# A change to a kernel

A Trainium2 kernel in raw Bass. Each change is traced through the code before it is run; then its result is given, and at the end why.

## The inputs

From the reference program:

~~~python
D_MODEL = 2048
BATCH = 1
SEQ = 256
DEPTH = 1
CHUNK = 64
HEAD_DIM = 64
N_Q_HEADS = 16
N_KV_HEADS = 4
Q_PER_KV = N_Q_HEADS // N_KV_HEADS
ATTN_WINDOW = 128
WIN_CHUNKS = ATTN_WINDOW // CHUNK
ATTN_WIDTH = N_Q_HEADS * HEAD_DIM
KV_WIDTH = N_KV_HEADS * HEAD_DIM
SGU_BLOCK = 128
SGU_GROUPS = 8
SGU_GROUP_DIM = 128
SGU_WIDTH = SGU_GROUPS * SGU_GROUP_DIM
SGU_OFFSET = ATTN_WIDTH + 2 * KV_WIDTH
IN_WIDTH = SGU_OFFSET + 2 * SGU_WIDTH
N_BRANCHES = 2
N_GROUPS = 4
EXPERTS_PER_GROUP = 8
N_EXPERTS = N_GROUPS * EXPERTS_PER_GROUP
TOP_K_IN_GROUP = 2
EXPERT_FF = 256
NORM_EPS = 1e-6
NEG_INF = -1e30
kernel_name = "hybrid_swa_sink_sgu_hmoe_block"
_drawn_inputs = setup_inputs
def setup_inputs(seed: int = 0) -> dict:
    key = jax.random.key(seed)
    ks = jax.random.split(key, 24)
    f32 = jnp.float32
    L, D = DEPTH, D_MODEL
    def nrm(k, shape, scale):
        return jax.random.normal(k, shape, f32) * scale
    return {
        "x": nrm(ks[0], (BATCH, SEQ, D), 1.0),
        "norm_mix_g": 1.0 + nrm(ks[1], (L, D), 0.02),
        "w_in": nrm(ks[2], (L, D, IN_WIDTH), D ** -0.5),
        "b_in": nrm(ks[3], (L, IN_WIDTH), 0.01),
        "attn_sinks": nrm(ks[4], (L, N_Q_HEADS), 0.5),
        "norm_v_g": 1.0 + nrm(ks[5], (L, SGU_WIDTH), 0.02),
        "w_spatial": nrm(ks[6], (L, SGU_GROUPS, SGU_BLOCK, SGU_BLOCK), SGU_BLOCK ** -0.5),
        "b_spatial": 1.0 + nrm(ks[7], (L, SGU_GROUPS, SGU_BLOCK), 0.1),
        "w_gate": nrm(ks[8], (L, D, N_BRANCHES * D), D ** -0.5),
        "b_gate": nrm(ks[9], (L, N_BRANCHES * D), 0.01),
        "w_branch_a": nrm(ks[10], (L, ATTN_WIDTH, D), ATTN_WIDTH ** -0.5),
        "w_branch_b": nrm(ks[11], (L, SGU_WIDTH, D), SGU_WIDTH ** -0.5),
        "w_out": nrm(ks[12], (L, D, D), D ** -0.5),
        "norm_ffn_g": 1.0 + nrm(ks[13], (L, D), 0.02),
        "w_router_group": nrm(ks[14], (L, D, N_GROUPS), D ** -0.5),
        "b_router_group": nrm(ks[15], (L, N_GROUPS), 0.01),
        "w_router_expert": nrm(ks[16], (L, D, N_EXPERTS), D ** -0.5),
        "b_router_expert": nrm(ks[17], (L, N_EXPERTS), 0.01),
        "w_e_gate": nrm(ks[18], (L, N_EXPERTS, D, EXPERT_FF), D ** -0.5),
        "w_e_up": nrm(ks[19], (L, N_EXPERTS, D, EXPERT_FF), D ** -0.5),
        "w_e_down": nrm(ks[20], (L, N_EXPERTS, EXPERT_FF, D), EXPERT_FF ** -0.5),
        "norm_final_g": 1.0 + nrm(ks[21], (D,), 0.02),
    }
def setup_inputs(seed=0):
    import zlib
    import numpy as np
    out = dict(_drawn_inputs(seed))
    spreads = {}
    factors = {'attn_sinks': 8.0,
     'b_gate': 7.261,
     'b_router_group': 43.125,
     'norm_final_g': 7.633,
     'b_in': 3.54,
     'norm_v_g': 3.661,
     'b_router_expert': 3.764}
    for name, (base, spread) in spreads.items():
        noise = np.random.default_rng([zlib.crc32(name.encode()), seed]).standard_normal(out[name].shape)
        drawn = base * np.exp(spread * noise) if base else spread * noise
        out[name] = __import__('jax').numpy.asarray(drawn.astype(out[name].dtype))
    for name, factor in factors.items():
        out[name] = (out[name] * factor).astype(out[name].dtype)
    return out
~~~

## The kernel

This version passes the check below. Parts that the changes do not touch are left out, as marked.

~~~python
from contextlib import ExitStack
import concourse.bass as bass
from concourse import mybir
F32 = mybir.dt.float32
F32R = mybir.dt.float32r
I32 = mybir.dt.int32
U32 = mybir.dt.uint32
ALU = mybir.AluOpType
ACT = mybir.ActivationFunctionType
AX_X = mybir.AxisListType.X
P = 128
KB = 1024
CHUNK, HEAD, Q_PER_KV = 64, 64, 4
COLS = 512
PIECE = 2048
# ... lines 16 to 22 stand in the diff
    def __init__(self, eng, sem, base=0):
        self.eng, self.sem, self.base, self.n = eng, sem, base, 0
# ... lines 25 to 32 left out
def build_trunk(nc, a, out):
    T, D = a["x"].shape[1], a["x"].shape[2]
    TT, KT = T // P, D // P
# ... lines 36 to 38 left out
    NKV = NH // Q_PER_KV
# ... lines 40 to 46 left out
    EPG = NE // NG
    FF = a["w_e_gate"].shape[3]
    NR = NG + NE
    A1, A2 = 3, IN_W // COLS - 3
    NC = D // COLS
    C_ROUND0 = A1 + A2
    D_ROUND0 = C_ROUND0 + 3 * NC
    DENSE = ROUND * (D_ROUND0 + NC)
    NP = EPG // 2
# ... lines 56 to 58 left out
    with ExitStack() as ctx:
# ... lines 60 to 62 left out
        def at(name, kb, shape, dt=F32):
            nbytes = 4
            for n in shape[1:]:
                nbytes *= n
            assert kb * KB + nbytes <= room, name
            return nc.alloc_sbuf_tensor_at(name, shape, dt, offset=base + int(kb * KB))
        def sem(name):
            return ctx.enter_context(nc.semaphore(name))
        bank = [ctx.enter_context(nc.psum_tensor(f"bank{i}", [P, COLS], F32)) for i in range(8)]
# ... lines 72 to 77 left out
        whi = [at(f"whi{s}", kb, [P, PIECE], F32R) for s, kb in enumerate((16, 24))]
        wlo = [at(f"wlo{s}", kb, [P, PIECE], F32R) for s, kb in enumerate((32, 40))]
# ... lines 80 to 90 stand in the diff
        sq0 = at("sq0", 168, [P, D])
        proj = at("proj", 128, [P, TT, IN_W])
        merged = at("merged", 128, [P, TT, D])
        sga = at("sga", 144, [P, TT, COLS])
# ... lines 95 to 101 left out
        selp = at("selp", 176, [P, TT, NP + 1, CAP], F32R)
        sel = at("sel", 178.5, [P, TT, P])
        selT = at("selT", 179.5, [P, T], F32R)
        p2 = at("p2", 180.5, [P, NP, P])
        hid = at("hid", 182.5, [P, FF])
# ... lines 107 to 113 stand in the diff
        hg_hi = [at(f"hg_hi{t}", 48 + 8 * t, [P, D], F32R) for t in range(TT)]
        hg_lo = [at(f"hg_lo{t}", 128 + 8 * t, [P, D], F32R) for t in range(TT)]
        hgt = at("hgt", 180, [P, COLS])
        xT_f = at("xT_f", 64, [P, KT, P])
        f_gu = at("f_gu", 144, [P, 2, KT, FF])
# ... lines 119 to 128 left out
        before = at("before", 193, [P, P])
# ... lines 130 to 197 left out
        over = rsmall("over", [P, TT, NM])
# ... lines 199 to 205 left out
        cw = at("cw", 197, [P, NP, 16])
        w_left = at("w_left", 198, [P, TT, NG, EPG])
# ... lines 208 to 215 stand in the diff
        hi_made, lo_made, piece_used = sem("hi_made"), sem("lo_made"), sem("piece_used")
# ... lines 217 to 239 left out
        left_made, left_full, ctl_made = sem("left_made"), sem("left_full"), sem("ctl_made")
# ... lines 241 to 249 stand in the diff
        f_hT_made, f_dn_full, f_added, w_left_made = sem("f_hT_made"), sem("f_dn_full"), sem("f_added"), sem("w_left_made")
        scat_full, added = sem("scat_full"), sem("added")
# ... lines 252 to 255 left out
        def await_used(eng, n):
            eng.wait_ge(piece_used, n + (DENSE_PARTS + 1))
        def await_chunk(eng, t, full, n, last_piece):
            if t == 0:
                eng.wait_ge(full, n + 1)
            else:
                await_used(eng, last_piece)
        OUT_BANKS = (2, 3, 4, 5)
# ... lines 264 to 289 stand in the diff
            return w[0].rearrange("(k p) (c n) -> p k c n", p=P, n=COLS)
        w_in_v, w_gate_v, w_out_v = chunked(a["w_in"]), chunked(a["w_gate"]), chunked(a["w_out"])
        w_a_v, w_b_v = chunked(a["w_branch_a"]), chunked(a["w_branch_b"])
        b_in_v = a["b_in"].rearrange("a (c n) -> a c n", n=COLS)
        b_gate_v = a["b_gate"].rearrange("a (c n) -> a c n", n=COLS)
        wg_v = a["w_e_gate"][0].rearrange("e (p k) f -> e p k f", p=P)
        wu_v = a["w_e_up"][0].rearrange("e (p k) f -> e p k f", p=P)
        wd_v = a["w_e_down"][0].rearrange("e (k p) d -> e p k d", p=P)
# ... lines 298 to 300 left out
        def _(sp):
# ... lines 302 to 346 left out
            sp.dma_start(wr[:, :, 0:NG], a["w_router_group"][0].rearrange("(k p) n -> p k n", p=P)).then_inc(wr_in, 16)
# ... lines 348 to 361 stand in the diff
                if n == 1:
                    sp.wait_ge(mT_lo_made, 2 * NC)
                    sp.wait_ge(acc_free, 2 * (A1 + A2 + NC) + 2)
                    sp.wait_ge(gb_free, 2 * NC + 2)
# ... lines 366 to 437 stand in the diff
            more = sp.value_load(ctl[0:1, 0:1], min_val=0, max_val=1)
            with sp.If(more == 1):
                sp.wait_ge(added, 8 * NG)
                for t in range(TT):
                    with sp.Fori(0, NE) as e:
                        sp.wait_ge(f_added, 4 * e + (4 * NE * t + 4))
                        sp.dma_start(f_gu[:, 0, :, :], wg_v[e, :, :, :]).then_inc(f_in, 16)
                        sp.dma_start(f_gu[:, 1, :, :], wu_v[e, :, :, :]).then_inc(f_in, 16)
                        sp.dma_start(f_dn[:], wd_v[e, :, :, :]).then_inc(f_in, 16)
            for u in range(2 * TT):
                t, h = divmod(u, 2)
                cols = slice(h * D // 2, (h + 1) * D // 2)
# ... lines 450 to 472 left out
        def _(act):
# ... lines 474 to 615 left out
            def residual_turned(n):
                for t in range(TT):
                    act.wait_ge(hT_h_full, 2 * n + t + 1)
                    act.activation(hT[:, :, t * P:(t + 1) * P], bank[2 + t][:].rearrange("p (k t) -> p k t", k=4),
                                   ACT.Copy).then_inc(hT_h_made, 1)
            with act.Fori(1, NC) as n:
                dense_hi(n + D_ROUND0, 0)
                dense_hi(n + D_ROUND0, 1)
                for t in range(TT):
                    act.wait_ge(acc_free, 2 * (A1 + A2 + NC) + 2 * n + t + 1)
                    act.wait_ge(hT_h_made, 2 * n)
                    act.activation(h_chunk[:, t, :], resid[:, t, bass.ds(n * COLS - COLS, COLS)],
                                   ACT.Copy).then_inc(h_chunk_made, 1)
                residual_squares(n - 1)
# ... lines 630 to 663 stand in the diff
                act.wait_ge(g_sum_made, EPG * i + j + 1)
                for h in range(2):
                    rows = slice(h * CAP, (h + 1) * CAP)
                    act.activation(s_act[rows, :], g_sum[:], ACT.Silu,
# ... lines 668 to 716 stand in the diff
# ... lines 717 to 745 left out
        def _(dve):
# ... lines 747 to 1014 left out
            with dve.Fori(2, NC) as n:
# ... lines 1016 to 1018 left out
                for k in range(1, ROUND):
# ... lines 1020 to 1031 stand in the diff
            dve.wait_ge(sq_h_made, TT * NC + 1)
            dve.tensor_reduce(ssq[:, 2 * TT:3 * TT], ssq_h[:], AX_X, ALU.add).then_inc(ssq_made, TT)
            inverse_mean(2, D)
# ... lines 1035 to 1097 left out
            def pick_pairs(i):
                for t in range(TT):
                    for r in range(NP + 1):
                        dve.tensor_scalar(selp[:, t, r, :], slot_one[:, 0:CAP],
                                          pos[:, t, bass.ds(NP * i + (NG + r % NP), 1)],
                                          None, ALU.is_equal).then_inc(selp_made, 1)
            def pick(i):
                for t in range(TT):
# ... lines 1106 to 1115 stand in the diff
            order.link(dve.reciprocal(gval[:], gsum[:]))
            dve.wait_ge(ee_made, 1)
            order.link(dve.tensor_scalar(es1[:], ee[:], 1.0, None, ALU.add))
# ... lines 1119 to 1129 left out
            gathered_v(0, 5)
            for t in range(TT):
                n = 2 * TT + t
# ... lines 1133 to 1141 stand in the diff
                dve.tensor_tensor(g_sum[:], bank[j % 2][0:CAP, 0:FF], g_low[:], ALU.add).then_inc(g_sum_made, 1)
            def hidden(i, j):
# ... lines 1144 to 1149 stand in the diff
                src = bank[7][:, 0:16 * NP].rearrange("p (r n) -> p r n", r=NP)
                dve.tensor_copy(cw[0:CAP, :, 0:n], src[0:CAP, :, 0:n]).then_inc(cw_made, 1)
                dve.tensor_copy(cw[CAP:P, 1:NP, 0:n], src[CAP:P, 0:NP - 1, 0:n]).then_inc(cw_made, 1)
                dve.tensor_copy(cw[CAP:P, 0:1, 0:n], src[CAP:P, NP - 1:NP, 0:n]).then_inc(cw_made, 1)
                dve.wait_ge(cw_made, 3 * i + 3)
                for r in range(NP):
                    dve.tensor_scalar(p2[:, r, :], slot_one[:], cw[:, r, bass.ds(i + (EPG + 1), 1)], None,
                                      ALU.is_equal).then_inc(p2_made, 1)
            def find_left():
                dve.wait_ge(left_full, 1)
                order.link(dve.tensor_scalar(ctlf[:], bank[7][:, 256:257], 0.5, None, ALU.is_gt))
                dve.tensor_copy(ctl[:], ctlf[:]).then_inc(ctl_made, 1)
            def output_lo(i):
                for b in range(NC):
                    dve.wait_ge(o_hi_made, 4 * i + b + 1)
                    cols = slice(b * COLS, (b + 1) * COLS)
                    dve.tensor_tensor(o_lo[:, cols], bank[2 + b][:], o_hi[:, cols], ALU.subtract).then_inc(o_lo_made, 1)
            def add(i, units, order):
                for u in units:
                    dst, b, t = order[u]
                    dve.wait_ge(scat_full, 8 * i + u + 1)
                    h = resid[:, t, b * COLS:(b + 1) * COLS]
                    dve.tensor_tensor(h, bank[dst][:], h, ALU.add).then_inc(added, 1)
# ... lines 1173 to 1209 stand in the diff
            def output_rows(t):
                n = 3 * TT + t
                dve.wait_ge(rstd_made, n + 1)
                for h in range(2):
                    cols = slice(h * D // 2, (h + 1) * D // 2)
                    dve.scalar_tensor_tensor(out=y_out[:, t, cols], in0=resid[:, t, cols], scalar=rstd[:, n:n + 1],
                                             in1=gfin[:, cols], op0=ALU.mult, op1=ALU.mult).then_inc(y_made, 1)
# ... lines 1217 to 1253 left out
        def _(pe):
            def three(o, x_hi, x_lo, w_hi, w_lo, start, stop):
                pe.matmul(o, x_hi, w_hi, start=start, stop=False)
                pe.matmul(o, x_lo, w_hi, start=False, stop=False)
                return pe.matmul(o, x_hi, w_lo, start=False, stop=stop)
# ... lines 1259 to 1452 left out
            for t in range(TT):
                pe.wait_ge(acc_free, 2 * (A1 + A2 + NC) + 2 + 2 * (NC - 1) + t + 1)
# ... lines 1455 to 1461 stand in the diff
            pe.matmul(bank[3][:, 0:NM], before[:], member[:, 1, :], start=True, stop=False)
# ... lines 1463 to 1481 stand in the diff
                pe.wait_ge(hid_made, EPG * i + j + 1)
                for f in range(2):
# ... lines 1484 to 1517 stand in the diff
                                       selp[:, t, r:r + 2, :].rearrange("p r s -> p (r s)").bitcast(F32), ca[:, t, :],
                                       start=(t == 0), stop=(t == TT - 1))
                mm.then_inc(cw_full, 1)
            def count_left():
                pe.wait_ge(left_made, 1)
                pe.wait_ge(cw_made, 3)
                pe.matmul(bank[7][:, 256:257], ones[:], left[:, 0:1], start=True, stop=False)
                pe.matmul(bank[7][:, 256:257], ones[:], left[:, 1:2], start=False, stop=True).then_inc(left_full, 1)
            def scatter(i, units, order):
                for u in units:
                    dst, b, t = order[u]
                    cols, tok = slice(b * COLS, (b + 1) * COLS), slice(t * P, (t + 1) * P)
                    pe.wait_ge(o_lo_made, 4 * i + max(b, dst - 2 if dst in OUT_BANKS else 0) + 1)
                    pe.matmul(bank[dst][:], selT[:, tok], o_hi[:, cols], start=True, stop=False)
                    pe.matmul(bank[dst][:], selT[:, tok], o_lo[:, cols], start=False, stop=True).then_inc(scat_full, 1)
            def group_t(i, after_another, another_follows):
# ... lines 1534 to 1558 stand in the diff
                        pe.wait_ge(sel_made, TT * i + TT)
                        if after_another:
                            pe.wait_ge(added, 8 * i)
                        else:
                            pe.wait_ge(ctl_made, 1)
# ... lines 1564 to 1599 stand in the diff
# ... lines 1600 to 1602 left out
            with pe.If(more == 1):
                pe.wait_ge(added, 8 * NG)
                for t in range(TT):
                    if t:
                        pe.wait_ge(f_added, 4 * NE * t + 4)
                    for k4 in range(4):
                        if k4 > 1:
                            pe.wait_ge(f_xT_made, 4 * t + k4 - 1)
                        for k in range(4):
                            cols = slice((4 * k4 + k) * P, (4 * k4 + k + 1) * P)
# ... lines 1613 to 1652 left out
~~~

## The check

Each version is built for the chip and then run in the instruction-level simulator with its race detector on. The run must end, and the outputs must be finite and agree with the reference within bounds. A version can fail by a data race, a semaphore race, a deadlock, NaN or inf, wrong values, a read of memory that it has not written, or a refusal by the build. The simulator fills memory that was never written with NaN and refuses most reads of bytes that still belong to an earlier tile.

## Change 1, to the kernel above

~~~diff
--- before.py
+++ after.py
@@ -16,7 +16,7 @@
 ROUND = 4
 EPS = 1e-6
 DENSE_RAW, DENSE_PARTS = 4, 2
-ROW = 6
+RING = 12
 CAP = 64
 LOWEST = -3.0e38
 class Chain:
@@ -80,11 +80,13 @@
         actT_hi = at("actT_hi", 64, [P, KT, T], F32R)
         actT_lo = at("actT_lo", 80, [P, KT, T], F32R)
         raw = at("raw", 96, [P, DENSE_RAW, PIECE])
-        o_hi = at("o_hi", 112, [P, D], F32R)
-        o_lo = at("o_lo", 120, [P, D], F32R)
-        xe = at("xe", 64, [P, KT, NP, 2, CAP], F32R)
-        slot = [at(f"slot{q}", kb, [P, PIECE]) for q, kb in enumerate((96, 104, 144, 152, 160, 168))]
-        extra = [at(f"extra{n}", kb, [P, PIECE]) for n, kb in enumerate((112, 120))]
+        xe = at("xe", 64, [P, KT, NP, CAP])
+        slot = [at(f"slot{q}", kb, [P, PIECE])
+                for q, kb in enumerate((144, 152, 160, 168, 96, 104, 112, 120, 32, 40, 80, 88))]
+        d_hi = at("d_hi", 16, [P, PIECE], F32R)
+        d_lo = at("d_lo", 24, [P, PIECE], F32R)
+        o_hi = at("o_hi", 16, [P, D], F32R)
+        o_lo = at("o_lo", 24, [P, D], F32R)
         x0 = at("x0", 128, [P, TT, D])
         xs0 = at("xs0", 144, [P, 4 * TT, KT // 4, P])
         g_rows = at("g_rows", 160, [2 * KT, P])
@@ -107,7 +109,9 @@
         s_act = at("s_act", 183.5, [P, FF])
         g_low = at("g_low", 184.5, [CAP, FF])
         g_sum = at("g_sum", 185.5, [CAP, FF])
-        hT_e = at("hT_e", 186.5, [P, 2, P])
+        hT_0 = at("hT_0", 186.5, [P, P])
+        hT_hi = at("hT_hi", 187, [P, P], F32R)
+        hT_lo = at("hT_lo", 187.5, [P, P], F32R)
         gfin = at("gfin", 80, [P, D])
         y_out = at("y_out", 48, [P, TT, D])
         sq2 = at("sq2", 128, [P, D])
@@ -208,8 +212,7 @@
         x_in = [sem(f"x_in{n}") for n in range(2 * TT)]
         g_in, gv_in, wsp_in, bs_in, sink_in = (sem(n) for n in ("g_in", "gv_in", "wsp_in", "bs_in", "sink_in"))
         raw_in = [sem(f"raw_in{s}") for s in range(DENSE_RAW)]
-        slot_in = [sem(f"slot_in{q}") for q in range(ROW)]
-        extra_in = [sem(f"extra_in{n}") for n in range(2)]
+        slot_in = [sem(f"slot_in{q}") for q in range(RING)]
         bias_a_in, bias_b_in = sem("bias_a_in"), sem("bias_b_in")
         resid_in, g2_in, wr_in, br_in, gf_in = (sem(n) for n in ("resid_in", "g2_in", "wr_in", "br_in", "gf_in"))
         out_done = sem("out_done")
@@ -241,9 +244,9 @@
         selp_made, sel_made, selT_full, selT_made = sem("selp_made"), sem("sel_made"), sem("selT_full"), sem("selT_made")
         xe_full, xe_by_act, xe_by_dve = sem("xe_full"), sem("xe_by_act"), sem("xe_by_dve")
         cw_full, cw_made, p2_made = sem("cw_full"), sem("cw_made"), sem("p2_made")
-        e_hi, e_lo, gu_used, d_used = sem("e_hi"), sem("e_lo"), sem("gu_used"), sem("d_used")
+        d_hi_made, d_lo_made, gu_used, d0_used, d1_used = (sem(n) for n in ("d_hi_made", "d_lo_made", "gu_used", "d0_used", "d1_used"))
         g_low_made, g_sum_made, silu_made, hid_made = sem("g_low_made"), sem("g_sum_made"), sem("silu_made"), sem("hid_made")
-        hT_full, hT_made = sem("hT_full"), sem("hT_made")
+        hT_full, hT_made, hT_lo_made = sem("hT_full"), sem("hT_made"), sem("hT_lo_made")
         o_full, o_hi_made, o_lo_made = sem("o_full"), sem("o_hi_made"), sem("o_lo_made")
         f_in, f_xT_full, f_xT_made, f_gu_full = sem("f_in"), sem("f_xT_full"), sem("f_xT_made"), sem("f_gu_full")
         f_silu_made, f_hid_made, f_hT_full = sem("f_silu_made"), sem("f_hid_made"), sem("f_hT_full")
@@ -264,26 +267,17 @@
         SCATTER = [(2, 0, 0), (3, 0, 1), (4, 1, 0), (5, 1, 1), (6, 2, 0), (7, 2, 1), (6, 3, 0), (7, 3, 1)]
         SCATTER_LAST = [(6, 0, 0), (7, 1, 0), (0, 2, 0), (1, 3, 0), (2, 0, 1), (3, 1, 1), (4, 2, 1), (5, 3, 1)]
         def gate_up_at(j, k4):
-            return 2 + k4 if j == 0 else (0, 1, 3, 4)[k4]
+            return k4 if j == 0 else 6 * j - 2 + (0, 1, 3, 4)[k4]
         def down_at(j, f):
-            return (j + 1, (2, 5)[f]) if j + 1 < EPG else (EPG, f)
-        def place(i, j, q):
-            first = isinstance(i, int) and i == 0
-            if first and j == 1 and q in (2, 3):
-                return extra[q - 2], extra_in[q - 2], 16 if q == 2 else 32
-            if q in (0, 1):
-                count = 240 * i + (32 * j if j < EPG else 240)
-            elif q in (2, 5):
-                count = 144 * i + 32 + 16 * j
-            else:
-                count = 256 * i + 32 * (j + 1)
-            if q in (2, 3) and not (first and j == 0):
-                count = count - (16 if q == 2 else 32)
-            return slot[q], slot_in[q], count
-        def hi_count(i, j, k4):
+            return 6 * EPG - 2 + f if j == EPG - 1 else 6 * j + 4 + (2, 5)[f]
+        PIECES = 6 * EPG
+        DOWNS = [down_at(j, f) for j in range(EPG) for f in range(2)]
+        assert PIECES % RING == 0
+        def arrived(i, n):
+            sizes = [16 if m in DOWNS else 32 for m in range(n % RING, PIECES, RING)]
+            return sum(sizes) * i + sum(sizes[:n // RING + 1])
+        def gu_count(i, j, k4):
             return 4 * EPG * i + 4 * j + k4
-        def down_count(i, j, f):
-            return 2 * EPG * i + 2 * j + f
         x_v = a["x"].rearrange("b (t p) d -> p (b t) d", p=P)
         out_v = out.rearrange("b (t p) d -> p (b t) d", p=P)
         def chunked(w):
@@ -348,14 +342,14 @@
             sp.dma_start(wr[:, :, NG:NR], a["w_router_expert"][0].rearrange("(k p) n -> p k n", p=P)).then_inc(wr_in, 16)
             with sp.Fori(1, NC) as n:
                 load_c(n)
-            def load_gate_up(i, j, k4, e):
-                dst, arrived, _ = place(i, j, gate_up_at(j, k4))
+            def load_gate_up(j, k4, e):
+                n = gate_up_at(j, k4) % RING
                 for h in range(2):
-                    sp.dma_start(dst[:, h * KB:(h + 1) * KB].rearrange("p (k f) -> p k f", f=FF),
-                                 (wg_v, wu_v)[h][e + j, :, 4 * k4:4 * k4 + 4, :]).then_inc(arrived, 16)
-            def load_down(i, j, f, e):
-                dst, arrived, _ = place(i, *down_at(j, f))
-                sp.dma_start(dst[:], wd_v[e + j, :, f, :]).then_inc(arrived, 16)
+                    sp.dma_start(slot[n][:, h * KB:(h + 1) * KB].rearrange("p (k f) -> p k f", f=FF),
+                                 (wg_v, wu_v)[h][e + j, :, 4 * k4:4 * k4 + 4, :]).then_inc(slot_in[n], 16)
+            def load_down(j, f, e):
+                n = down_at(j, f) % RING
+                sp.dma_start(slot[n][:], wd_v[e + j, :, f, :]).then_inc(slot_in[n], 16)
             load_round(D_ROUND0, full(w_out_v, 0))
             for n in range(1, NC):
                 load_round(D_ROUND0 + n, full(w_out_v, n))
@@ -366,72 +360,82 @@
                     sp.dma_start(br[:, 0:NG], wide(a["b_router_group"])).then_inc(br_in, 16)
                     sp.dma_start(br[:, NG:NR], wide(a["b_router_expert"])).then_inc(br_in, 16)
                 if n < 3:
-                    load_gate_up(0, 0, 2 * n - 2, 0)
-                    load_gate_up(0, 0, 2 * n - 1, 0)
-            for k4 in range(2):
-                sp.wait_ge(lo_made, DENSE_RAW + DENSE - ROUND + k4 + 1)
-                load_gate_up(0, 1, k4, 0)
-            sp.wait_ge(lo_made, DENSE_RAW + DENSE - ROUND + 3)
-            load_down(0, 0, 0, 0)
-            sp.wait_ge(lo_made, DENSE_RAW + DENSE)
-            load_gate_up(0, 1, 2, 0)
-            def after_lo(i, j, k4):
-                sp.wait_ge(e_lo, hi_count(i, j, k4) + 1)
+                    load_gate_up(0, 2 * n - 2, 0)
+                    load_gate_up(0, 2 * n - 1, 0)
+            def after_raw(k):
+                sp.wait_ge(lo_made, DENSE_RAW + DENSE - ROUND + k + 1)
+            after_raw(0)
+            load_gate_up(1, 0, 0)
+            after_raw(1)
+            load_gate_up(1, 1, 0)
+            after_raw(2)
+            load_down(0, 0, 0)
+            after_raw(3)
+            load_gate_up(1, 2, 0)
+            await_used(sp, DENSE - 2)
+            load_gate_up(1, 3, 0)
+            await_used(sp, DENSE - 1)
+            load_down(0, 1, 0)
+            load_gate_up(2, 0, 0)
+            load_gate_up(2, 1, 0)
+            def after_gate_up(i, j, k4):
+                sp.wait_ge(gu_used, gu_count(i, j, k4) + 1)
             def after_down(i, j, f):
-                sp.wait_ge(d_used, down_count(i, j, f) + 1)
-            def load_row(i, j, e):
-                first = isinstance(i, int) and i == 0
-                if j == 0:
-                    after_down(i - 1, EPG - 2, 0)
-                    load_gate_up(i, 0, 0, e)
-                    after_lo(i - 1, EPG - 1, 2)
-                    load_gate_up(i, 0, 1, e)
-                    after_lo(i - 1, EPG - 1, 3)
-                    load_gate_up(i, 0, 2, e)
-                    after_down(i - 1, EPG - 2, 1)
-                    load_gate_up(i, 0, 3, e)
-                elif j == 1:
-                    if not first:
-                        after_down(i - 1, EPG - 1, 0)
-                        load_gate_up(i, 1, 0, e)
-                        after_down(i - 1, EPG - 1, 1)
-                        load_gate_up(i, 1, 1, e)
-                        after_lo(i, 0, 0)
-                        load_down(i, 0, 0, e)
-                        after_lo(i, 0, 1)
-                        load_gate_up(i, 1, 2, e)
-                    after_lo(i, 0, 2)
-                    load_gate_up(i, 1, 3, e)
-                    after_lo(i, 0, 3)
-                    load_down(i, 0, 1, e)
-                elif j < EPG:
-                    after_lo(i, j - 1, 0)
-                    load_gate_up(i, j, 0, e)
-                    after_lo(i, j - 1, 1)
-                    load_gate_up(i, j, 1, e)
-                    if first and j == 2:
-                        after_lo(i, 0, 0)
-                    else:
-                        after_down(i, j - 2, 0)
-                    load_down(i, j - 1, 0, e)
-                    if first and j == 2:
-                        after_lo(i, 0, 1)
-                    else:
-                        after_lo(i, j - 1, 2)
-                    load_gate_up(i, j, 2, e)
-                    after_lo(i, j - 1, 3)
-                    load_gate_up(i, j, 3, e)
-                    after_down(i, j - 2, 1)
-                    load_down(i, j - 1, 1, e)
-                else:
-                    for f in range(2):
-                        after_lo(i, EPG - 1, f)
-                        load_down(i, EPG - 1, f, e)
-            for j in range(1, EPG + 1):
-                load_row(0, j, 0)
+                sp.wait_ge((d0_used, d_lo_made)[f], EPG * i + j + 1)
+            def load_first(i, e):
+                after_down(i - 1, EPG - 3, 0)
+                load_gate_up(0, 0, e)
+                after_gate_up(i - 1, EPG - 2, 2)
+                load_gate_up(0, 1, e)
+                after_gate_up(i - 1, EPG - 2, 3)
+                load_gate_up(0, 2, e)
+                after_down(i - 1, EPG - 3, 1)
+                load_gate_up(0, 3, e)
+                after_gate_up(i - 1, EPG - 1, 0)
+                load_gate_up(1, 0, e)
+                after_gate_up(i - 1, EPG - 1, 1)
+                load_gate_up(1, 1, e)
+                after_down(i - 1, EPG - 2, 0)
+                load_down(0, 0, e)
+                after_gate_up(i - 1, EPG - 1, 2)
+                load_gate_up(1, 2, e)
+                after_gate_up(i - 1, EPG - 1, 3)
+                load_gate_up(1, 3, e)
+                after_down(i - 1, EPG - 2, 1)
+                load_down(0, 1, e)
+                after_down(i - 1, EPG - 1, 0)
+                load_gate_up(2, 0, e)
+                after_down(i - 1, EPG - 1, 1)
+                load_gate_up(2, 1, e)
+            def load_rest(i, e):
+                after_gate_up(i, 0, 0)
+                load_down(1, 0, e)
+                after_gate_up(i, 0, 1)
+                load_gate_up(2, 2, e)
+                after_gate_up(i, 0, 2)
+                load_gate_up(2, 3, e)
+                after_gate_up(i, 0, 3)
+                load_down(1, 1, e)
+                for j in range(3, EPG):
+                    after_gate_up(i, j - 2, 0)
+                    load_gate_up(j, 0, e)
+                    after_gate_up(i, j - 2, 1)
+                    load_gate_up(j, 1, e)
+                    after_down(i, j - 3, 0)
+                    load_down(j - 1, 0, e)
+                    after_gate_up(i, j - 2, 2)
+                    load_gate_up(j, 2, e)
+                    after_gate_up(i, j - 2, 3)
+                    load_gate_up(j, 3, e)
+                    after_down(i, j - 3, 1)
+                    load_down(j - 1, 1, e)
+                for f in range(2):
+                    after_gate_up(i, EPG - 2, f)
+                    load_down(EPG - 1, f, e)
+            load_rest(0, 0)
             with sp.Fori(1, NG) as i:
-                for j in range(EPG + 1):
-                    load_row(i, j, i * EPG)
+                load_first(i, i * EPG)
+                load_rest(i, i * EPG)
             sp.wait_ge(gu_used, 4 * EPG * NG)
             sp.dma_start(gfin[:], wide(a["norm_final_g"].rearrange("(a n) -> a n", a=1))).then_inc(gf_in, 16)
             sp.wait_ge(ctl_made, 1)
@@ -630,34 +634,30 @@
                 dense_hi(n + D_ROUND0, 2)
                 residual_turned(n - 1)
                 dense_hi(n + D_ROUND0, 3)
-            def expert_hi(i, j, k4):
-                n = hi_count(i, j, k4)
-                if isinstance(i, int) and i == 0 and j == 0 and k4 < 2:
-                    await_used(act, DENSE - 2 + k4)
-                else:
-                    act.wait_ge(gu_used, n - 1)
-                src, arrived, count = place(i, j, gate_up_at(j, k4))
-                act.wait_ge(arrived, count)
-                act.activation(whi[k4 % 2][:], src[:], ACT.Copy).then_inc(e_hi, 1)
-            expert_hi(0, 0, 0)
+            def down_hi(i, j):
+                if j:
+                    act.wait_ge(d1_used, EPG * i + j)
+                elif not (isinstance(i, int) and i == 0):
+                    act.wait_ge(scat_full, 8 * i)
+                n = down_at(j, 1)
+                act.wait_ge(slot_in[n % RING], arrived(i, n))
+                act.activation(d_hi[:], slot[n % RING][:], ACT.Copy).then_inc(d_hi_made, 1)
             bring_table(ACT.Sqrt)
             residual_turned(NC - 1)
             residual_squares(NC - 1)
             root(2)
-            expert_hi(0, 0, 1)
             act.wait_ge(gmax_made, 1)
             for t in range(TT):
                 act.activation(gexp[:, t, :], gl8[:, t, 0:NG], ACT.Exp, bias=ngm[:, t:t + 1],
                                accum_out=gsum[:, t:t + 1]).then_inc(gexp_made, 1)
             act.wait_ge(ed_made, 1)
             act.activation(ee[:], ed[:], ACT.Exp).then_inc(ee_made, 1)
-            def gathered_a(i, kt):
-                act.wait_ge(xe_full, KT * i + kt + 1)
-                act.activation(xe[:, kt, :, :, :].rearrange("p r h s -> p h r s"),
-                               bank[6 + kt % 2][:].rearrange("p (h r s) -> p h r s", h=2, r=NP),
+            def gathered_a(i, q):
+                act.wait_ge(xe_full, KT // 2 * i + q + 1)
+                act.activation(xe[:, 2 * q:2 * q + 2, :, :].rearrange("p k r s -> p (k r s)"), bank[6 + q % 2][:],
                                ACT.Copy).then_inc(xe_by_act, 1)
             def gate_low(i, j):
-                act.wait_ge(gu_used, hi_count(i, j, 3) + 1)
+                act.wait_ge(gu_used, gu_count(i, j, 3) + 1)
                 act.activation(g_low[:], bank[j % 2][CAP:P, 0:FF], ACT.Copy).then_inc(g_low_made, 1)
             def silu(i, j):
                 act.wait_ge(cw_made, 3 * i + 3)
@@ -668,49 +668,45 @@
                                    scale=cw[0:CAP, j // 2, EPG:EPG + 1]).then_inc(silu_made, 1)
             def hidden_turned(i, j):
                 act.wait_ge(hT_full, EPG * i + j + 1)
-                act.activation(hT_e[:], bank[j % 2][:, 0:2 * P].rearrange("p (a b) -> p a b", a=2),
-                               ACT.Copy).then_inc(hT_made, 1)
+                act.activation(hT_0[:], bank[j % 2][:, 0:P], ACT.Copy).then_inc(hT_made, 1)
+                if j:
+                    act.wait_ge(d1_used, EPG * i + j)
+                act.activation(hT_hi[:], bank[j % 2][:, P:2 * P], ACT.Copy).then_inc(hT_made, 1)
             def output_hi(i):
                 for b in range(NC):
                     if b < 3:
                         act.wait_ge(o_full, 3 * i + b + 1)
                     else:
-                        act.wait_ge(d_used, down_count(i, EPG - 1, 1) + 1)
+                        act.wait_ge(d1_used, EPG * i + EPG)
                     act.activation(o_hi[:, b * COLS:(b + 1) * COLS], bank[2 + b][:], ACT.Copy).then_inc(o_hi_made, 1)
             def group_a(i, after_another, another_follows):
                 if after_another:
                     output_hi(i - 1)
-                for j in range(EPG):
-                    expert_hi(i, j, 2)
-                    if j:
-                        hidden_turned(i, j - 1)
-                    expert_hi(i, j, 3)
-                    if j < EPG - 1:
-                        expert_hi(i, j + 1, 0)
-                        gate_low(i, j)
-                        expert_hi(i, j + 1, 1)
-                        silu(i, j)
+                for j in range(EPG - 1):
+                    gate_low(i, j)
+                    silu(i, j)
                     if j == 1:
                         act.wait_ge(selT_full, i + 1)
                         act.activation(selT[:], bank[6][:, 0:T], ACT.Copy).then_inc(selT_made, 1)
-                if another_follows:
-                    expert_hi(i + 1, 0, 0)
-                gate_low(i, EPG - 1)
+                    hidden_turned(i, j)
+                    down_hi(i, j)
+                last = EPG - 1
+                gate_low(i, last)
                 if another_follows:
                     gathered_a(i + 1, 0)
-                silu(i, EPG - 1)
+                silu(i, last)
                 if another_follows:
                     gathered_a(i + 1, 2)
-                    expert_hi(i + 1, 0, 1)
-                hidden_turned(i, EPG - 1)
+                hidden_turned(i, last)
+                down_hi(i, last)
                 if another_follows:
-                    for kt in range(4, KT, 2):
-                        gathered_a(i + 1, kt)
+                    gathered_a(i + 1, 4)
+                    gathered_a(i + 1, 6)
                 else:
                     output_hi(i)
             bring_table(ACT.Silu)
-            for kt in range(0, KT, 2):
-                gathered_a(0, kt)
+            for q in range(0, KT // 2, 2):
+                gathered_a(0, q)
             group_a(0, False, True)
             with act.Fori(1, NG - 1) as i:
                 group_a(i, True, True)
@@ -1020,12 +1016,10 @@
                     dense_lo(n + D_ROUND0, k)
                     if k == 2:
                         gained(n - 2)
-            def expert_lo(i, j, k4):
-                dve.wait_ge(e_hi, hi_count(i, j, k4) + 1)
-                dve.tensor_tensor(wlo[k4 % 2][:], place(i, j, gate_up_at(j, k4))[0][:], whi[k4 % 2][:],
-                                  ALU.subtract).then_inc(e_lo, 1)
+            def down_lo(i, j):
+                dve.wait_ge(d_hi_made, EPG * i + j + 1)
+                dve.tensor_tensor(d_lo[:], slot[down_at(j, 1) % RING][:], d_hi[:], ALU.subtract).then_inc(d_lo_made, 1)
             gained(NC - 2)
-            expert_lo(0, 0, 0)
             evac_out(NC - 1)
             gained(NC - 1)
             add_logits(NC - 2)
@@ -1106,10 +1100,10 @@
                     dve.tensor_scalar(sel[:, t, :], slot_one[:], pos[:, t, bass.ds(i, 1)], None,
                                       ALU.is_equal).then_inc(sel_made, 1)
             pick_pairs(0)
-            def gathered_v(i, kt):
-                dve.wait_ge(xe_full, KT * i + kt + 1)
-                dve.tensor_copy(xe[:, kt, :, :, :].rearrange("p r h s -> p h r s"),
-                                bank[6 + kt % 2][:].rearrange("p (h r s) -> p h r s", h=2, r=NP)).then_inc(xe_by_dve, 1)
+            def gathered_v(i, q):
+                dve.wait_ge(xe_full, KT // 2 * i + q + 1)
+                dve.tensor_copy(xe[:, 2 * q:2 * q + 2, :, :].rearrange("p k r s -> p (k r s)"),
+                                bank[6 + q % 2][:]).then_inc(xe_by_dve, 1)
             gathered_v(0, 1)
             dve.tensor_scalar(left[:], kept[:], -1.0, 1.0, ALU.mult, ALU.add).then_inc(left_made, 1)
             dve.wait_ge(gexp_made, TT)
@@ -1133,9 +1127,7 @@
                 dve.tensor_scalar(ca[:, t, 0:EPG], ca[:, t, 0:EPG], rstd[:, n:n + 1], None, ALU.mult).then_inc(ca_made, 1)
                 dve.tensor_copy(ca[:, t, EPG:EPG + 1], rstd[:, n:n + 1]).then_inc(ca_made, 1)
                 dve.tensor_copy(ca[:, t, EPG + 1:EPG + 1 + NG], pos[:, t, 0:NG]).then_inc(ca_made, 1)
-            for kt in range(7, KT, 2):
-                gathered_v(0, kt)
-            expert_lo(0, 0, 1)
+            gathered_v(0, 7)
             pick(0)
             def gate_sum(i, j):
                 dve.wait_ge(g_low_made, EPG * i + j + 1)
@@ -1144,6 +1136,9 @@
                 dve.wait_ge(silu_made, 2 * EPG * i + 2 * j + 2)
                 dve.scalar_tensor_tensor(out=hid[:], in0=bank[j % 2][:, FF:2 * FF], scalar=cw[:, j // 2, j:j + 1],
                                          in1=s_act[:], op0=ALU.mult, op1=ALU.mult).then_inc(hid_made, 1)
+            def hidden_lo(i, j):
+                dve.wait_ge(hT_made, 2 * EPG * i + 2 * j + 2)
+                dve.tensor_tensor(hT_lo[:], bank[j % 2][:, P:2 * P], hT_hi[:], ALU.subtract).then_inc(hT_lo_made, 1)
             def weights(i):
                 dve.wait_ge(cw_full, i + 1)
                 n = EPG + 1 + NG
@@ -1173,37 +1168,32 @@
             def group_v(i, after_another, another_follows):
                 if after_another:
                     output_lo(i - 1)
-                for j in range(EPG):
-                    expert_lo(i, j, 2)
-                    if j == 0:
-                        weights(i)
-                        if not after_another:
-                            find_left()
-                    expert_lo(i, j, 3)
-                    if j == 0 and after_another:
-                        add(i - 1, range(0, 6), SCATTER)
-                    if j < EPG - 1:
-                        expert_lo(i, j + 1, 0)
-                        gate_sum(i, j)
-                        expert_lo(i, j + 1, 1)
-                        hidden(i, j)
-                    if j == 0 and after_another:
-                        add(i - 1, range(6, 8), SCATTER)
+                weights(i)
+                if after_another:
+                    add(i - 1, range(8), SCATTER)
+                else:
+                    find_left()
+                for j in range(EPG - 1):
+                    gate_sum(i, j)
+                    hidden(i, j)
                     if j == 1 and another_follows:
                         dve.wait_ge(selT_full, i + 1)
                         pick(i + 1)
                         pick_pairs(i + 1)
-                if another_follows:
-                    expert_lo(i + 1, 0, 0)
-                gate_sum(i, EPG - 1)
+                    hidden_lo(i, j)
+                    down_lo(i, j)
+                last = EPG - 1
+                gate_sum(i, last)
                 if another_follows:
                     gathered_v(i + 1, 1)
-                hidden(i, EPG - 1)
+                hidden(i, last)
                 if another_follows:
                     gathered_v(i + 1, 3)
-                    expert_lo(i + 1, 0, 1)
-                    for kt in range(5, KT, 2):
-                        gathered_v(i + 1, kt)
+                hidden_lo(i, last)
+                down_lo(i, last)
+                if another_follows:
+                    gathered_v(i + 1, 5)
+                    gathered_v(i + 1, 7)
                 else:
                     output_lo(i)
                     add(i, range(8), SCATTER_LAST)
@@ -1455,7 +1445,6 @@
                 turn_residual(t, resid, (NC - 1) * COLS)
             pe.wait_ge(lgs_made, 2 * NC)
             route(NC - 1)
-            pe.wait_ge(e_lo, 1)
             keep_clock(24, whi[0][:, 0:COLS], bank[5][:])
             pe.wait_ge(member_made, TT * NG)
             pe.matmul(bank[2][:, 0:NM], before[:], member[:, 0, :], start=True, stop=True).then_inc(rank_full, 1)
@@ -1463,19 +1452,22 @@
             pe.matmul(bank[3][:, 0:NM], ones[:], member[:, 0, :], start=False, stop=True).then_inc(rank_full, 1)
             keep_clock(8, whi[0][:, 0:COLS], bank[5][:])
             def gate_up(i, j, k4):
-                n, s, r, dst = hi_count(i, j, k4), k4 % 2, j // 2, bank[j % 2]
-                if k4 == 0 and not (isinstance(i, int) and i == 0 and j < 2):
-                    pe.wait_ge(hT_made, EPG * i + j - 1)
+                n, r, dst = gate_up_at(j, k4), j // 2, bank[j % 2]
+                if k4 == 0 and j > 1:
+                    pe.wait_ge(hT_made, 2 * EPG * i + 2 * j - 2)
+                    pe.wait_ge(hT_lo_made, EPG * i + j - 1)
+                elif k4 == 0 and not (isinstance(i, int) and i == 0):
+                    pe.wait_ge(hT_made, 2 * EPG * i + 2 * j - 2)
+                    pe.wait_ge(hT_lo_made, EPG * i + j - 1)
                 if j == 0:
-                    pe.wait_ge(xe_by_act, KT // 2 * i + 2 * k4 + 2)
-                    pe.wait_ge(xe_by_dve, KT // 2 * i + 2 * k4 + 2)
-                pe.wait_ge(e_lo, n + 1)
+                    pe.wait_ge(xe_by_act, KT // 4 * i + k4 + 1)
+                    pe.wait_ge(xe_by_dve, KT // 4 * i + k4 + 1)
+                pe.wait_ge(slot_in[n % RING], arrived(i, n))
+                w = slot[n % RING][:].rearrange("p (u k f) -> p u k f", u=2, k=4)
                 for k in range(4):
-                    kt = 4 * k4 + k
-                    x = xe[:, kt, r, :, :].rearrange("p h s -> p (h s)")
-                    for part in (whi, wlo):
-                        mm = pe.matmul(dst[:], x, part[s][:].rearrange("p (u k f) -> p u k f", u=2, k=4)[:, :, k, :],
-                                       start=(kt == 0 and part is whi), stop=(kt == KT - 1 and part is wlo))
+                    kt, h = 4 * k4 + k, k % 2
+                    mm = pe.matmul(dst[h * CAP:(h + 1) * CAP, :], xe[:, kt, r, :], w[:, :, k, :],
+                                   start=kt < 2, stop=kt >= KT - 2)
                 mm.then_inc(gu_used, 1)
             def turn_hidden(i, j):
                 pe.wait_ge(p2_made, NP * i + j // 2 + 1)
@@ -1484,34 +1476,44 @@
                     mm = pe.matmul(bank[j % 2][:, f * P:(f + 1) * P], hid[:, f * P:(f + 1) * P], p2[:, j // 2, :],
                                    start=True, stop=True)
                 mm.then_inc(hT_full, 1)
-            def down(i, j, f, blocks):
+            def down_0(i, j, blocks):
+                n = down_at(j, 0)
                 if blocks[0] == 0:
-                    pe.wait_ge(hT_made, EPG * i + j + 1)
-                src, arrived, count = place(i, *down_at(j, f))
+                    pe.wait_ge(hT_made, 2 * EPG * i + 2 * j + 1)
+                    pe.wait_ge(slot_in[n % RING], arrived(i, n))
+                for b in blocks:
+                    mm = pe.matmul(bank[2 + b][:], hT_0[:], slot[n % RING][:, b * COLS:(b + 1) * COLS],
+                                   start=(j == 0), stop=False)
+                if blocks[-1] == NC - 1:
+                    mm.then_inc(d0_used, 1)
+            def down_1(i, j, blocks):
                 if blocks[0] == 0:
-                    pe.wait_ge(arrived, count)
-                last = j == EPG - 1 and f == 1
+                    pe.wait_ge(hT_lo_made, EPG * i + j + 1)
+                    pe.wait_ge(d_lo_made, EPG * i + j + 1)
+                last = j == EPG - 1
                 for b in blocks:
-                    mm = pe.matmul(bank[2 + b][:], hT_e[:, f, :], src[:, b * COLS:(b + 1) * COLS],
-                                   start=(j == 0 and f == 0), stop=last)
+                    cols = slice(b * COLS, (b + 1) * COLS)
+                    mm = three(bank[2 + b][:], hT_hi[:], hT_lo[:], d_hi[:, cols], d_lo[:, cols], False, last)
                     if last and b < 3:
                         mm.then_inc(o_full, 1)
                 if blocks[-1] == NC - 1:
-                    mm.then_inc(d_used, 1)
-            def gather(i, kts):
+                    mm.then_inc(d1_used, 1)
+            def gather(i, qs):
                 pe.wait_ge(selp_made, TT * (NP + 1) * i + TT * (NP + 1))
-                for kt in kts:
-                    if kt > 1:
-                        pe.wait_ge(xe_by_dve if kt % 2 else xe_by_act, KT // 2 * i + kt // 2)
-                    for h, part in enumerate((hg_hi, hg_lo)):
+                for q in qs:
+                    if q > 1:
+                        pe.wait_ge(xe_by_dve if q % 2 else xe_by_act, KT // 4 * i + q // 2)
+                    for h in range(2):
+                        kt = 2 * q + h
                         for t in range(TT):
-                            mm = pe.matmul(bank[6 + kt % 2][:, h * 256:(h + 1) * 256], part[t][:, kt * P:(kt + 1) * P],
-                                           selp[:, t, 0:NP, :].rearrange("p r s -> p (r s)"),
-                                           start=(t == 0), stop=(t == TT - 1))
+                            for part in (hg_hi, hg_lo):
+                                mm = pe.matmul(bank[6 + q % 2][:, h * 256:(h + 1) * 256], part[t][:, kt * P:(kt + 1) * P],
+                                               selp[:, t, 0:NP, :].rearrange("p r s -> p (r s)"),
+                                               start=(t == 0 and part is hg_hi), stop=(t == TT - 1 and part is hg_lo))
                     mm.then_inc(xe_full, 1)
             def gather_weights(i):
                 pe.wait_ge(ca_made, 3 * TT)
-                pe.wait_ge(xe_by_dve, KT // 2 * i + KT // 2)
+                pe.wait_ge(xe_by_dve, KT // 4 * i + KT // 4)
                 for r in range(NP):
                     for t in range(TT):
                         mm = pe.matmul(bank[7][:, 16 * r:16 * r + EPG + 1 + NG],
@@ -1534,25 +1536,24 @@
                 gate_up(i, 0, 0)
                 gather_weights(i)
                 gate_up(i, 0, 1)
-                if not after_another:
-                    count_left()
                 if after_another:
                     pe.wait_ge(selT_made, i)
                     scatter(i - 1, range(0, 4), SCATTER)
+                else:
+                    count_left()
                 gate_up(i, 0, 2)
                 if after_another:
                     pe.wait_ge(cw_made, 3 * i + 3)
-                    pe.wait_ge(xe_by_act, KT // 2 * i + KT // 2)
+                    pe.wait_ge(xe_by_act, KT // 4 * i + KT // 4)
                     scatter(i - 1, range(4, 6), SCATTER)
                 gate_up(i, 0, 3)
+                if after_another:
+                    pe.wait_ge(added, 8 * (i - 1) + 6)
+                    scatter(i - 1, range(6, 8), SCATTER)
                 for j in range(1, EPG):
                     gate_up(i, j, 0)
-                    if j == 1:
-                        if after_another:
-                            pe.wait_ge(added, 8 * (i - 1) + 6)
-                            scatter(i - 1, range(6, 8), SCATTER)
-                    else:
-                        down(i, j - 2, 1, (2, 3))
+                    if j > 1:
+                        down_1(i, j - 2, (2, 3))
                     turn_hidden(i, j - 1)
                     gate_up(i, j, 1)
                     if j == 1:
@@ -1564,36 +1565,34 @@
                         for t in range(TT):
                             mm = pe.transpose(bank[6][:, t * P:(t + 1) * P], sel[:, t, :], ident[:])
                         mm.then_inc(selT_full, 1)
-                    down(i, j - 1, 0, (0, 1))
+                    down_0(i, j - 1, (0, 1))
                     gate_up(i, j, 2)
-                    down(i, j - 1, 0, (2, 3))
+                    down_0(i, j - 1, (2, 3))
                     gate_up(i, j, 3)
-                    down(i, j - 1, 1, (0, 1))
+                    down_1(i, j - 1, (0, 1))
                 last = EPG - 1
                 if another_follows:
                     pe.wait_ge(selT_made, i + 1)
                     gather(i + 1, range(0, 2))
-                down(i, last - 1, 1, (2, 3))
+                down_1(i, last - 1, (2, 3))
                 if another_follows:
-                    gather(i + 1, range(2, 4))
+                    gather(i + 1, range(2, 3))
                 turn_hidden(i, last)
                 if another_follows:
-                    gather(i + 1, range(4, 7))
-                down(i, last, 0, (0, 1))
+                    gather(i + 1, range(3, 5))
+                down_0(i, last, (0, 1))
                 if another_follows:
-                    gather(i + 1, range(7, 10))
-                down(i, last, 0, (2, 3))
+                    gather(i + 1, range(5, 6))
+                down_0(i, last, (2, 3))
                 if another_follows:
-                    gather(i + 1, range(10, 13))
-                down(i, last, 1, (0, 1))
-                if another_follows:
-                    gather(i + 1, range(13, 16))
-                down(i, last, 1, (2, 3))
+                    gather(i + 1, range(6, 8))
+                down_1(i, last, (0, 1))
+                down_1(i, last, (2, 3))
                 if not another_follows:
                     pe.wait_ge(selT_made, i + 1)
                     scatter(i, range(8), SCATTER_LAST)
             pe.wait_ge(hg_made, TT * NC + 1)
-            gather(0, range(KT))
+            gather(0, range(KT // 2))
             group_t(0, False, True)
             with pe.Fori(1, NG - 1) as i:
                 group_t(i, True, True)
~~~

### Trace

1. The hunks in order.
 - Constants: `ROW = 6` becomes `RING = 12`.
 - Buffers: `xe` shrinks to `[P, KT, NP, CAP]` F32 at 64. `slot` becomes twelve 8 KiB pieces at 144, 152, 160, 168, 96, 104, 112, 120, 32, 40, 80, 88. `d_hi`/`o_hi` share 16 and `d_lo`/`o_lo` share 24.
 - Small buffers: `hT_e` is split into `hT_0`, `hT_hi`, `hT_lo` at 186.5, 187, 187.5.
 - Semaphores: twelve `slot_in`; `d_hi_made`, `d_lo_made`, `d0_used`, `d1_used`, `hT_lo_made` replace `e_hi`, `e_lo`, `d_used`, `extra_in`.
 - Index helpers: `gate_up_at`, `down_at`, `arrived`, `gu_count`.
 - SP: new ring loading, `load_first` and `load_rest`. The `gfin` load stands as context.
 - ACT: `down_hi` replaces `expert_hi`; gathers go by pairs `q`; `hidden_turned` is split.
 - DVE: `down_lo`, `hidden_lo`, paired `gathered_v`, reordered `group_v`.
 - PE: an `e_lo` wait is dropped; `gate_up` is F32 with two 64-row outputs; `down_0`, `down_1`, `gather` over `q`; group order.

2. Sizes. KT = 16, T = 256, EPG = 8, NP = 4, NG = 4, FF = 256, NC = 4. `xe` is 16·4·64·4 = 16384 bytes, so 64..80 KiB. Slots 10 and 11 take 80..88 and 88..96, which `xe` no longer covers. `hT_lo` reaches 188, where `hT_e` ended at 187.5. Whether a left-out buffer sits at 187.5..188 cannot be told from the printed lines.

3. Piece numbers. `gate_up_at(0, k4)` gives 0..3; expert 1 gives 4, 5, 7, 8; `down_at(0, f)` gives 6, 9; expert 2 gives 10, 11, 13, 14; `down_at(1, f)` gives 12, 15. Expert 7 gives 40, 41, 43, 44; `down_at(6, f)` gives 42, 45; `down_at(7, f)` is `6 * EPG - 2 + f` = 46, 47. All 48 numbers are used once and 48 % 12 = 0.

4. First loads. Is each overlaid region free? Pieces 0..3 land at 144..176, the addresses of the old slots 2..5, under the same waits. Pieces 4..7 land on `raw` 0..3 after `lo_made` reaches DENSE_RAW+DENSE-ROUND+1..+4; the last equals DENSE_RAW+DENSE, since ROUND = 4. Piece 8 lands on `wlo0` after `await_used(sp, DENSE - 2)` and piece 9 on `wlo1` after `await_used(sp, DENSE - 1)`, which match piece parity. Pieces 10 and 11 cover `actT_lo`, whose dense matmuls have then been used. Left-out buffers in 80..96 are not visible.

5. Ring reuse: piece n needs n-12 consumed. Piece 12 waits gate_up(0,0), piece 0. Piece 16 (expert 3) waits gate_up(1,0), piece 4. Piece 18, down(2,0), waits `d0_used` for expert 0, piece 6. Piece 21 waits `d_lo_made` 1, which follows ACT's and DVE's reads of slot 9. Pieces 46 and 47 wait gate_up(6,0) and (6,1), pieces 34 and 35. In the next group piece 0 waits down(5,0), piece 36, and pieces 10 and 11 wait down(7,0) and (7,1). The ring is consistent inside itself.

6. Arrival counts. Slot 10 holds 10, 22, 34, 46: sizes 32, 32, 32, 16. `arrived(0, 46)` = 112 and `arrived(1, 10)` = 112+32 = 144. Each successor load follows the consumer of its predecessor, so no wait is met by another piece.

7. Does anything else write a ring slot? The unchanged tail of SP reads `sp.wait_ge(gu_used, 4 * EPG * NG)` and then `sp.dma_start(gfin[:], ...)`. `gfin = at("gfin", 80, [P, D])` is 2048·4 bytes, 80..88 KiB, exactly slot 10. Formerly 80..88 belonged to `xe`, last read by `gate_up`, so `gu_used` = 128 covered it.
 Now the last user of slot 10 is piece 46, expert 7's first down half. PE in group 3 runs gate_up(3,7,3), which brings `gu_used` to 128, and afterwards `down_1(i, last - 1, (2, 3))`, `turn_hidden(i, last)`, `down_0(i, last, (0, 1))` and `down_0(i, last, (2, 3))`. `down_0` reads `slot[n % RING]` with n = 46, hence slot 10.
 Between `gu_used` = 128 and that read stand ACT's `gate_low` and `silu`, DVE's `hidden`, the turning and `hidden_turned`. SP waits for none of them: no `d0_used` wait precedes the `gfin` DMA.

8. Could another chain order them? SP's latest earlier waits are `after_gate_up(3, 6, 0)` and `(3, 6, 1)`, before loading pieces 46 and 47. Neither these nor `gu_used` says anything of `down_0(3, 7)`. The load of piece 46 itself is waited on only by PE, at `slot_in[10]`, inside `down_0`. So `gfin` is unordered with PE's read of slot 10 and with the earlier DMA's write of it. The Trainium skill's page on DMA states that two DMAs through the same engine are not ordered without a wait on the completion semaphore. The suspicion holds.

9. Shared `d_hi`/`o_hi`. `output_hi` writes block b after `o_full` 3i+b+1, or after `d1_used` for block 3, so the final `three` on those columns is done. `d_lo` was made from `d_hi` earlier, and PE waited `d_lo_made`. Next group, `down_hi(i, 0)` waits `scat_full` 8i, so every scatter has read `o_hi` and `o_lo`; `down_lo` follows through `d_hi_made`. This closes.

10. `hT` buffers. `hT_hi` is rewritten after `d1_used` of j-1. `hidden_lo` waits `hT_made` 16i+2j+2, which is after that. For j = 0 in a later group, `output_hi(i-1)` already waited `d1_used`. `hT_0` is rewritten after `hT_full`, which PE raises behind `down_0(j-1)`; the skill's TensorE page says matmuls complete in program order. Gate banks are guarded by `hT_made` and `hT_lo_made`. These close.

11. `gate_up` halves. h = k % 2 sends even kt to rows 0..63 and odd kt to 64..127, with start for kt = 0 and 1. The PSUM page says `first_mm` clears only the quadrants written, so the second start leaves the first half's bits. `g_sum` adds both halves; the up half is summed through `p2`. A 64-row output starting at 64 is a permitted start partition, and the operands are both F32.

12. The dropped `e_lo` wait. `keep_clock` now reads dense `whi[0]`; ACT's first write of `d_hi` comes after `hT_full` 1, which PE raises later. Closed. The `xe_full` counts (8 per group) agree with 4 per engine, and `gather_weights` waits `xe_by_dve` 4i+4 before bank 7. No wait cycle shows: SP loads pieces in order of use, and DVE adds all eight scatters while PE needs only six before issuing the last two.

13. Weighing. The one fault found is in step 7. It needs no special schedule, since the orderings are absent in every run: `gfin` overwrites 80..88 while piece 46 is still to be read. On a chip its consequence could also be wrong values, but in the check the race detector meets the unordered accesses first. The unseen 187.5..188 region is only a possibility. The forecast is a data race on slot 10 between the `gfin` load and the last `down_0`, or with the load of that piece.

Verdict before the run: it fails with a data race (chance of passing: 4 in 100).

### Result

The version failed with a data race.

~~~text
RaceCondition: Single-core race (core 0)
WRITE(gfin_105) without proper synchronization with prior op WRITE(slot10_74) that updates slot_in10 to 448, but this WRITE only waited on slot_in10 >= 432. Both are SDMA packets (numbered per (queue, engine) ring, over the whole run, in the order their producers registered them): prior is packets on HWDGE queue of SP (qSPDynamicHW) engines 0,1,2,3,4,5,6,7,8,9,10,11,12,13,14,15 (#534 on engine 0); current is packets on HWDGE queue of SP (qSPDynamicHW) engines 0,1,2,3,4,5,6,7,8,9,10,11,12,13,14,15 (#536 on engine 0): same ring (engine 0), but no packet from #534 up to (not including) #536 carri [cut]
Prior Instruction I-1055 :  SP DMACopy wait:S[gu_used]>=R[SP_tmp_1052] out=[dt.float32@slot10_74_set:[[2048, 128], [1, 2048]], R64[SP_bcreg0_lo:SP_bcreg0_hi]] in=[dt.float32@in_w_e_down_set:R[SP_tmp_1013][[2048, 128], [1, 2048]], R64[SP_bcreg0_lo:SP_bcreg0_hi]] queue=qSPDynamicHW mode=Copy oob_is_err=True cce_op=AluOpType.bypass single_packet=False ant_dge_precooked=True  update:S[slot_in10]+=16
Current Instruction I-1067 :  SP DMACopy wait:S[gu_used]>=128 out=[dt.float32@gfin_105_set:[[2048, 128], [1, 2048]]] in=[dt.float32@in_norm_final_g_set:[[0, 128], [1, 2048]]] queue=qSPDynamicHW mode=Copy oob_is_err=True cce_op=AluOpType.bypass single_packet=False ant_dge_precooked=True  update:S[gf_in]+=16
~~~

## Trying a fix

Step 7 found this fault: `gfin` waits only for `gu_used` 128 and overwrites `slot10`, whose last load raises `slot_in10` to 448. The last `down_0` provides the missing order, through its `slot_in10` wait and `d0_used` = 32.

~~~diff
--- before.py
+++ after.py
@@ -437,5 +437,5 @@
                 load_first(i, i * EPG)
                 load_rest(i, i * EPG)
-            sp.wait_ge(gu_used, 4 * EPG * NG)
+            sp.wait_ge(d0_used, EPG * NG)
             sp.dma_start(gfin[:], wide(a["norm_final_g"].rearrange("(a n) -> a n", a=1))).then_inc(gf_in, 16)
             sp.wait_ge(ctl_made, 1)
~~~

`d0_used` rises once per expert, so 8 * 4 = 32 comes only with the matmul that ends piece 46's use. PE has by then waited for `slot_in10` 448, so the old DMA write and the read both precede `gfin`. Earlier `gate_up` calls come before it in PE's order. SP has loaded every piece by this wait, so no cycle arises. The remaining risk is a fault hidden in the final output, in the fallback branch or in a left-out buffer. Chance of passing: 87 in 100.

The patched version passed the check.

The run confirms, in the simulator and not on a chip, that a wait for `d0_used` = 32 orders `gfin` after piece 46's load and its last read. It is a cure. It gives up the overlap of the `gfin` load with the last group's final `down_0` and the hidden work before it. A place last read by `gate_up` would let the old wait stand. The run tests no hunk alone.

## Why change 1 failed

The deciding rule comes from the Trainium skill's DMA page: being on one engine or queue does not order a later DMA's write after an earlier DMA's write. The page has the later DMA issued behind a wait for the first one's completion semaphore. That wait may be another engine's, if the issuer in turn waits for that engine, as the patch does through PE and `d0_used`.

In the passing kernel 80..88 belonged to `xe`, last read by `gate_up`, so the `gu_used` wait sufficed.

A chip would be at risk too: the two writes are unordered, and PE's later read of piece 46 can meet `gfin` data; not run there.

The trace in hindsight. Steps 7 and 8 decided it, and both hold in their finding. The message names the load of piece 46 against `gfin`; the read by PE follows from the code and is not named.

Step 7's words that no `d0_used` wait precedes the `gfin` DMA are too broad: `after_down` in `load_rest` waits for `d0_used` as far as expert 4 of the last group (29), but in the failing version no wait reaches the 32 that expert 7 needs. Step 6's 112 per group, times four, is the message's 448.

The patched version passed with the buffers where change 1 put them, `gfin` included. For the simulator only, that settles the doubts left in steps 2 and 4 about unseen buffers at 187.5..188 and in 80..96. The trace named no second fault.

To carry over. When a change gives bytes to a new buffer, look for unchanged later loads placed on those bytes, and check that their wait covers the new buffer's last write and last reader, and not only those of the old one.
